# A change to a kernel

A Trainium2 kernel in Tile. Each change is traced through the code before it is run; then its result is given, and at the end why.

## The inputs

From the reference program:

~~~python
D_MODEL = 2048
BATCH = 1
SEQ = 256
DEPTH = 2
A_HEAD_DIM = 128
A_WIDTH = D_MODEL // 2
A_HEADS = A_WIDTH // A_HEAD_DIM
DILATED_BRANCHES = ((128, 1), (512, 4), (2048, 16))
BAND_BLOCK = 128
B_CHANNELS = D_MODEL - A_WIDTH
CONV_WIDTH = 31
C_HEADS = 4
C_V_WIDTH = D_MODEL
C_V_DIM = C_V_WIDTH // C_HEADS
C_QK_DIM = C_V_DIM // 2
C_QK_WIDTH = C_HEADS * C_QK_DIM
C_CHUNK = 64
FFN_HIDDEN = 4 * D_MODEL
DEEPNORM_ALPHA = (2 * DEPTH) ** 0.25
DEEPNORM_BETA = (8 * DEPTH) ** -0.25
LN_EPS = 1e-5
N_EVEN = (DEPTH + 1) // 2
N_ODD = DEPTH // 2
EVEN_IN_WIDTH = 3 * A_WIDTH + 2 * B_CHANNELS
ODD_IN_WIDTH = 2 * C_QK_WIDTH + 2 * C_V_WIDTH + 2 * C_HEADS
kernel_name = "dilated_conv_mlstm_deepnorm_hybrid"
_drawn_inputs = setup_inputs
def setup_inputs(seed: int = 0) -> dict:
    key = jax.random.key(seed)
    ks = iter(jax.random.split(key, 32))
    def nrm(shape, scale):
        return scale * jax.random.normal(next(ks), shape, jnp.float32)
    D = D_MODEL
    x = nrm((BATCH, SEQ, D), 1.0)
    even_col = jnp.ones((EVEN_IN_WIDTH,), jnp.float32).at[2 * A_WIDTH:3 * A_WIDTH].set(DEEPNORM_BETA)
    even_w_in = nrm((N_EVEN, D, EVEN_IN_WIDTH), D ** -0.5) * even_col
    even_conv_w = nrm((N_EVEN, CONV_WIDTH, B_CHANNELS), CONV_WIDTH ** -0.5)
    even_conv_b = nrm((N_EVEN, B_CHANNELS), 0.02)
    even_conv_ln_g = 1.0 + nrm((N_EVEN, B_CHANNELS), 0.05)
    even_conv_ln_b = nrm((N_EVEN, B_CHANNELS), 0.02)
    even_w_out = nrm((N_EVEN, D, D), D ** -0.5 * DEEPNORM_BETA)
    odd_col = jnp.ones((ODD_IN_WIDTH,), jnp.float32).at[2 * C_QK_WIDTH:2 * C_QK_WIDTH + C_V_WIDTH].set(DEEPNORM_BETA)
    odd_w_in = nrm((N_ODD, D, ODD_IN_WIDTH), D ** -0.5) * odd_col
    odd_igate_b = nrm((N_ODD, C_HEADS), 0.1)
    odd_fgate_b = jnp.linspace(3.0, 6.0, C_HEADS, dtype=jnp.float32)[None, :] + nrm((N_ODD, C_HEADS), 0.1)
    odd_norm_g = 1.0 + nrm((N_ODD, C_V_WIDTH), 0.05)
    odd_w_out = nrm((N_ODD, C_V_WIDTH, D), C_V_WIDTH ** -0.5 * DEEPNORM_BETA)
    mix_ln_g = 1.0 + nrm((DEPTH, D), 0.05)
    mix_ln_b = nrm((DEPTH, D), 0.02)
    ffn_w1 = nrm((DEPTH, D, FFN_HIDDEN), D ** -0.5 * DEEPNORM_BETA)
    ffn_w2 = nrm((DEPTH, FFN_HIDDEN, D), FFN_HIDDEN ** -0.5 * DEEPNORM_BETA)
    ffn_ln_g = 1.0 + nrm((DEPTH, D), 0.05)
    ffn_ln_b = nrm((DEPTH, D), 0.02)
    return {"x": x, "even_w_in": even_w_in, "even_conv_w": even_conv_w, "even_conv_b": even_conv_b,
            "even_conv_ln_g": even_conv_ln_g, "even_conv_ln_b": even_conv_ln_b, "even_w_out": even_w_out,
            "odd_w_in": odd_w_in, "odd_igate_b": odd_igate_b, "odd_fgate_b": odd_fgate_b,
            "odd_norm_g": odd_norm_g, "odd_w_out": odd_w_out, "mix_ln_g": mix_ln_g, "mix_ln_b": mix_ln_b,
            "ffn_w1": ffn_w1, "ffn_w2": ffn_w2, "ffn_ln_g": ffn_ln_g, "ffn_ln_b": ffn_ln_b}
def setup_inputs(seed=0):
    import zlib
    import numpy as np
    out = dict(_drawn_inputs(seed))
    spreads = {}
    factors = {'even_conv_b': 8.0,
     'even_conv_ln_g': 6.087,
     'even_conv_ln_b': 8.0,
     'odd_igate_b': 64.0,
     'odd_norm_g': 6.064}
    for name, (base, spread) in spreads.items():
        noise = np.random.default_rng([zlib.crc32(name.encode()), seed]).standard_normal(out[name].shape)
        drawn = base * np.exp(spread * noise) if base else spread * noise
        out[name] = __import__('jax').numpy.asarray(drawn.astype(out[name].dtype))
    for name, factor in factors.items():
        out[name] = (out[name] * factor).astype(out[name].dtype)
    return out
~~~

## The kernel

This version passes the check below.

~~~python
import math
from contextlib import ExitStack
import numpy as np
import concourse.bass as bass
import concourse.tile as tile
from concourse import mybir
from concourse._compat import with_exitstack
FT = mybir.dt.float32
FR = mybir.dt.float32r
I32 = mybir.dt.int32
AF = mybir.ActivationFunctionType
OP = mybir.AluOpType
D = 2048
T = 256
KT = D // 128
DEPTH = 2
ALPHA = float((2 * DEPTH) ** 0.25)
EPS = 1e-5
HID = 4 * D
TAPS = 31
NH = 8
EQ = float(128 ** -0.5)
NBUF = 8
XBUF = 4
RAWBUF = 4
SKEW = 6
HOLD = 4
MAGIC = float(0x5F3759DF - 0x00400000)
TAP_RATE = 2.1
GATE_AT = [64 * (k // 4) + 8 * (k % 4) for k in range(KT)]
GW = 64 * 3 + 24 + 128
class Group:
    def __init__(self, name, w, base, act, pairs):
        self.name, self.w, self.base, self.act, self.pairs = name, w, base, act, pairs
def stage_order(items, head, tail):
    n, d, order = len(items), SKEW, []
    lo = 0
    if head:
        lo = 8
        order += [(t, 0) for t in items[:d]]
        for i in range(lo - d):
            order += [(items[i], 1), (items[d + i], 0)]
        order += [(t, 1) for t in items[lo - d:lo]]
    hi = n - d if tail else n
    order += [(t, tb) for t in items[lo:hi] for tb in (0, 1)]
    return order + [(t, tb) for tb in (0, 1) for t in items[hi:]]
@with_exitstack
def trunk_kernel(ctx, tc, a, out):
    nc = tc.nc
    V, A, PE, SY = nc.vector, nc.scalar, nc.tensor, nc.sync
    const = ctx.enter_context(tc.tile_pool(name="const", bufs=1, side="left"))
    acts = ctx.enter_context(tc.tile_pool(name="acts", bufs=1, side="left"))
    wraw = ctx.enter_context(tc.tile_pool(name="wraw", bufs=RAWBUF, side="left"))
    wsplit = ctx.enter_context(tc.tile_pool(name="wsplit", bufs=NBUF, side="left"))
    stat = ctx.enter_context(tc.tile_pool(name="stat", bufs=4, side="left"))
    psum = ctx.enter_context(tc.tile_pool(name="psum", bufs=2, space=bass.MemoryType.PSUM))
    ctx.enter_context(tc.manual_schedule())
    act = {}
    for n in "AB":
        act[n] = (acts.tile([128, KT, T], FR, name=f"act{n}h"), acts.tile([128, KT, T], FR, name=f"act{n}l"))
    ident = const.tile([128, 128], FT, name="ident")
    ones = const.tile([128, 128], FT, name="ones")
    eps = const.tile([128, 2], FT, name="eps")
    groups = []
    for i, n in enumerate(("u0", "u1", "u2", "u3", "v0", "k0", "q0", "k1", "q1", "v1")):
        groups.append(Group("E" + n, "we_in", i * 8, "A", [(2 * j, 2 * j + 1) for j in range(8)]))
    for half in range(2):
        for n in range(4):
            groups.append(Group(f"EO{half}{n}", "we_out", (half * 4 + n) * 4, "B",
                                [(8 * half + 2 * j, 8 * half + 2 * j + 1) for j in range(4)]))
    full = [(2 * j, 2 * j + 1) for j in range(8)]
    def ffn(layer):
        for c in range(4):
            for n in range(4):
                groups.append(Group(f"F{layer}u{c}{n}", f"w1_{layer}", (c * 4 + n) * 8, "A", full))
            for n in range(4):
                groups.append(Group(f"F{layer}d{c}{n}", f"w2_{layer}", (c * 4 + n) * 8, "B", full))
    ffn(0)
    for i, n in enumerate(("k0", "q0", "v0", "v1", "o0", "o1", "k1", "q1", "v2", "v3", "o2", "o3")):
        groups.append(Group("D" + n, "wo_in", i * 8, "A", full))
    for n in range(4):
        groups.append(Group(f"DO{n}", "wo_out", n * 8, "B", full))
    ffn(1)
    tiles, stages = [], {}
    for g in groups:
        for i in range(len(g.pairs)):
            key = {"E": 0, "F0": 1, "D": 2, "F1": 3}[g.name[:1] if g.name[0] != "F" else g.name[:2]]
            stages.setdefault(key, []).append((g, len(tiles), i))
            tiles.append((g.w, g.base + i))
    steps = []
    for key in range(4):
        steps += stage_order(stages[key], key > 0, True)
    units = []
    last, first_use, start, end, when, seen = {}, {}, {}, {}, {}, {}
    for u, ((g, j, i), tb) in enumerate(steps):
        k = seen.get((g.name, tb), 0)
        seen[g.name, tb] = k + 1
        units.append((g, j, g.pairs[i], tb, k == 0, k == len(g.pairs) - 1))
        start.setdefault(g.name, u)
        first_use.setdefault(j, u)
        last[j] = when[g.name, i, tb] = end[g.name, tb] = u
    hold = set()
    tasks = {}
    def at(u, f, *args):
        tasks.setdefault(u, []).append((f, args))
    raws, hl = {}, {}
    state = {"raw": 0, "split": 0}
    extra = {"pool": None}
    slots = {"base": [], "extra": []}
    def load_one():
        j = state["raw"]
        if j < len(tiles):
            w, i = tiles[j]
            raws[j] = wraw.tile([128, 1024], FT, name="raw")
            if j == 0:
                for c in (slice(0, 512), slice(512, 1024)):
                    SY.dma_start(raws[j][:, c], a[w][i][:, c])
            else:
                SY.dma_start(raws[j], a[w][i])
            state["raw"] += 1
    def split_one(u):
        j = state["split"]
        if j == len(tiles) or (u in hold and first_use[j] > u + HOLD):
            return
        for k, pool, n in (("extra", extra["pool"], XBUF), ("base", wsplit, NBUF)):
            if pool is None:
                continue
            while slots[k] and last[slots[k][0]] < u:
                slots[k].pop(0)
            if len(slots[k]) < n:
                slots[k].append(j)
                break
        else:
            return
        r = raws.pop(j)
        h = pool.tile([128, 1024], FR, name="wh")
        l = pool.tile([128, 1024], FR, name="wl")
        for c in (slice(0, 512), slice(512, 1024)) if j == 0 else (slice(0, 1024),):
            A.activation(h[:, c], r[:, c], AF.Copy)
            V.tensor_tensor(l[:, c], r[:, c], h.bitcast(FT)[:, c], op=OP.subtract)
        hl[j] = (h, l)
        state["split"] += 1
        load_one()
    def open_extra():
        extra["s"] = ExitStack()
        extra["pool"] = extra["s"].enter_context(tc.tile_pool(name="wsplit2", bufs=XBUF, side="right"))
    def stop_extra():
        extra["pool"] = None
    def close_extra():
        extra["s"].close()
        slots["extra"].clear()
    def to_act(name, kt, tp, cols, src=None):
        h, l = act[name]
        A.activation(h[:, kt, cols], tp, AF.Copy)
        V.tensor_tensor(l[:, kt, cols], tp, h.bitcast(FT)[:, kt, cols], op=OP.subtract)
    def transpose4(src, width=4):
        tp = psum.tile([128, 512], FT, name="tp")
        for i in range(width):
            PE.transpose(tp[:, i * 128:(i + 1) * 128], src[:, i * 128:(i + 1) * 128], ident)
        return tp
    def rsqrt(v, n, pool, shape, tag):
        nh = pool.tile(shape, FT, name=tag + "nh")
        yi = pool.tile(shape, I32, name=tag + "yi")
        y = pool.tile(shape, FT, name=tag + "y")
        t = pool.tile(shape, FT, name=tag + "t")
        V.tensor_scalar(nh, v, EPS, -0.5, op0=OP.add, op1=OP.mult)
        V.tensor_scalar(yi, nh.bitcast(I32), 0x7FFFFFFF, 1, op0=OP.bitwise_and, op1=OP.logical_shift_right)
        V.tensor_scalar(y.bitcast(I32), yi, -1.0, MAGIC, op0=OP.mult, op1=OP.add)
        for _ in range(3):
            if n == 1:
                V.scalar_tensor_tensor(t, y, nh, y, op0=OP.mult, op1=OP.mult)
            else:
                V.tensor_tensor(t, y, y, op=OP.mult)
                V.tensor_tensor(t, t, nh, op=OP.mult)
            V.scalar_tensor_tensor(y, t, 1.5, y, op0=OP.add, op1=OP.mult)
        return y
    xh, xl = act["A"]
    def load_x(i):
        r = wraw.tile([128, 1024], FT, name="raw")
        for c in (slice(0, 512), slice(512, 1024)) if i == 0 else (slice(0, 1024),):
            SY.dma_start(r[:, c], a["xt"][i][:, c])
        return r
    def split_x(i, r):
        n = 2 if i == 0 else 4
        for k in range(0, 4, n):
            s = slice(4 * i + k, 4 * i + k + n)
            r3 = r[:, k * T:(k + n) * T].rearrange("p (k t) -> p k t", t=T)
            A.activation(xh[:, s, :], r3, AF.Copy)
            V.tensor_tensor(xl[:, s, :], r3, xh.bitcast(FT)[:, s, :], op=OP.subtract)
    r = load_x(0)
    load_one()
    split_x(0, r)
    for i in range(1, 4):
        r = load_x(i)
        split_one(0)
        load_one()
        split_x(i, r)
        split_one(0)
    while state["raw"] < state["split"] + RAWBUF:
        load_one()
    SY.dma_start(ident, a["ident"])
    V.memset(ones, 1.0 / 1024.0)
    V.memset(eps, EPS)
    def warm(f):
        A.activation(eps[:, 1:2], eps[:, 0:1], f)
    cstack = ctx.enter_context(ExitStack())
    conv_p = cstack.enter_context(tc.tile_pool(name="convp", bufs=1, side="left"))
    astack = ExitStack()
    att_p = astack.enter_context(tc.tile_pool(name="attp", bufs=1, side="right"))
    box = {}
    PAD = TAPS - 1
    hT = conv_p.tile([128, 8, PAD + T], FT, name="hT")
    cv = conv_p.tile([128, 8, T], FT, name="cv")
    cpar = conv_p.tile([128, 8, TAPS + 3], FT, name="cpar")
    def even_consts():
        SY.dma_start(cpar, a["cpar"])
        V.memset(hT[:, :, 0:PAD], 0.0)
    at(0, even_consts)
    def glu(acc, i, tb):
        sg = conv_p.tile([128, 256], FT, name="c1", bufs=4)
        gl = conv_p.tile([128, 256], FT, name="c2", bufs=4)
        A.activation(sg, acc[:, 256:], AF.Sigmoid)
        V.tensor_tensor(gl, acc[:, :256], sg, op=OP.mult)
        box["glu", i, tb] = gl
    def glu_t(i, tb):
        tp = transpose4(box.pop(("glu", i, tb)), 2)
        A.activation(hT[:, 2 * i:2 * i + 2, PAD + tb * 128:PAD + (tb + 1) * 128],
                     tp[:, :256].rearrange("p (c t) -> p c t", t=128), AF.Copy)
    def tap(ct, k):
        w = cpar[:, ct, k:k + 1]
        if k == 0:
            V.tensor_scalar(cv[:, ct, :], hT[:, ct, 0:T], w, cpar[:, ct, TAPS:TAPS + 1],
                            op0=OP.mult, op1=OP.add)
        else:
            V.scalar_tensor_tensor(cv[:, ct, :], hT[:, ct, k:k + T], w, cv[:, ct, :],
                                   op0=OP.mult, op1=OP.add)
    posts = {}
    for i in range(4):
        posts[f"Eu{i}"] = lambda acc, tb, u, i=i: (at(u + 1, glu, acc, i, tb), at(u + 7, glu_t, i, tb))
    pos = 0.0
    for i in range(4):
        pos = max(pos, end[f"Eu{i}", 1] + 9)
        for k in range(TAPS):
            for ct in (2 * i, 2 * i + 1):
                at(int(pos), tap, ct, k)
                pos += 1.0 / TAP_RATE
    conv_end = int(pos) + 1
    def conv_mean():
        m = psum.tile([128, 512], FT, name="sd")
        for ct in range(8):
            PE.matmul(m[:, :T], ones, cv[:, ct, :], start=ct == 0, stop=ct == 7)
        box["cm"] = m
    def conv_center(ct):
        V.tensor_tensor(cv[:, ct, :], cv[:, ct, :], box["cm"][:, :T], op=OP.subtract)
        sq = conv_p.tile([128, T], FT, name="c1", bufs=4)
        A.activation(sq, cv[:, ct, :], AF.Square)
        box["sq", ct] = sq
    def conv_var(ct):
        if ct == 0:
            box["cvar"] = psum.tile([128, 512], FT, name="sd")
        PE.matmul(box["cvar"][:, :T], ones, box.pop(("sq", ct)), start=ct == 0, stop=ct == 7)
    def conv_rstd():
        box["crs"] = rsqrt(box.pop("cvar")[:, :T], 0, conv_p, [128, T], "c")
    def conv_norm(ct):
        dn = conv_p.tile([128, T], FT, name="c2", bufs=4)
        V.tensor_tensor(dn, cv[:, ct, :], box["crs"], op=OP.mult)
        g, b = cpar[:, ct, TAPS + 1:TAPS + 2], cpar[:, ct, TAPS + 2:TAPS + 3]
        sg = conv_p.tile([128, T], FT, name="c1", bufs=4)
        A.activation(sg, dn, AF.Sigmoid, scale=g, bias=b)
        A.activation(dn, dn, AF.Identity, scale=g, bias=b)
        box["cz", ct] = (sg, dn)
    def conv_silu(ct):
        sg, dn = box["cz", ct]
        V.tensor_tensor(sg, sg, dn, op=OP.mult)
        A.activation(act["B"][0][:, 8 + ct, :], sg, AF.Copy)
    def conv_low(ct):
        sg, dn = box.pop(("cz", ct))
        h, l = act["B"]
        V.tensor_tensor(l[:, 8 + ct, :], sg, h.bitcast(FT)[:, 8 + ct, :], op=OP.subtract)
    u = conv_end + 1
    at(u, conv_mean)
    at(u + 1, warm, AF.Sigmoid)
    for ct in range(8):
        at(u + 3 + ct // 4, conv_center, ct)
        at(u + 6 + ct // 2, conv_var, ct)
    at(u + 11, conv_rstd)
    for ct in range(8):
        at(u + 14 + ct, conv_norm, ct)
        at(u + 15 + ct, conv_silu, ct)
        at(u + 16 + ct, conv_low, ct)
    conv_done = u + 24
    assert u + 17 <= start["EO10"], (conv_end, u, start["EO10"])
    qT, kT, vv = {}, {}, {}
    def evac(acc, key, tb, scale):
        s = att_p.tile([128, 512], FT, name="stg", bufs=2)
        A.activation(s, acc, AF.Copy, scale=scale)
        box["stg", key, tb] = s
    def evac_t(key, tb, store, pool, tag):
        tp = transpose4(box.pop(("stg", key, tb)))
        if tb == 0:
            store[key] = pool.tile([128, 4, T], FT, name=tag)
        A.activation(store[key][:, :, tb * 128:(tb + 1) * 128], tp.rearrange("p (c t) -> p c t", t=128), AF.Copy)
    def v_evac(acc, key, tb, pool, store, bufs):
        if tb == 0:
            store[key] = pool.tile([128, 2, 512], FT, name="vv", bufs=bufs)
        A.activation(store[key][:, tb, :], acc, AF.Copy)
    for i in range(2):
        posts[f"Eq{i}"] = lambda acc, tb, u, i=i: (at(u + 1, evac, acc, ("q", i), tb, EQ),
                                                   at(u + 3, evac_t, ("q", i), tb, qT, att_p, "qT"))
        posts[f"Ek{i}"] = lambda acc, tb, u, i=i: (at(u + 1, evac, acc, ("k", i), tb, 1.0),
                                                   at(u + 3, evac_t, ("k", i), tb, kT, att_p, "kT"))
        posts[f"Ev{i}"] = lambda acc, tb, u, i=i: at(u + 1, v_evac, acc, i, tb, att_p, vv, 2)
    def bias_load(h):
        b = att_p.tile([128, 384], FT, name="bias", bufs=2)
        SY.dma_start(b, a["abias"][h])
        box["bias", h] = b
    def scores(h):
        i, j = divmod(h, 4)
        q, k = qT["q", i], kT["k", i]
        s = psum.tile([128, 512], FT, name="sd")
        PE.matmul(s[:, 0:128], q[:, j, 0:128], k[:, j, 0:128], start=True, stop=True)
        PE.matmul(s[:, 128:384], q[:, j, 128:256], k[:, j, 0:256], start=True, stop=True)
        b = box.pop(("bias", h))
        p = att_p.tile([128, 384], FT, name="P", bufs=2)
        nm = stat.tile([128, 2], FT, name="nm")
        sm = stat.tile([128, 2], FT, name="sm")
        rs = stat.tile([128, 2], FT, name="rs")
        for tb, c in ((0, slice(0, 128)), (1, slice(128, 384))):
            V.tensor_tensor_reduce(out=p[:, c], in0=s[:, c], in1=b[:, c], scale=-1.0, scalar=3.0e38,
                                   op0=OP.add, op1=OP.min, accum_out=nm[:, tb:tb + 1])
        for tb, c in ((0, slice(0, 128)), (1, slice(128, 384))):
            A.activation(p[:, c], p[:, c], AF.Exp, scale=-1.0, bias=nm[:, tb:tb + 1], accum_out=sm[:, tb:tb + 1])
        box["P", h] = (p, sm, rs)
    def soft_scale(h):
        p, sm, rs = box["P", h]
        V.reciprocal(rs, sm)
        for tb, c in ((0, slice(0, 128)), (1, slice(128, 384))):
            A.activation(p[:, c], p[:, c], AF.Copy, scale=rs[:, tb:tb + 1])
        box["P", h] = p
    def p_t(h):
        tp = transpose4(box.pop(("P", h)), 3)
        pt = att_p.tile([128, 384], FT, name="PT", bufs=5)
        A.activation(pt[:, 0:256], tp[:, 0:256], AF.Copy)
        A.activation(pt[:, 256:384], tp[:, 256:384], AF.Copy)
        box["PT", h] = pt
    def pv(h):
        i, j = divmod(h, 4)
        pt, v = box.pop(("PT", h)), vv[i]
        o = psum.tile([128, 512], FT, name="sd")
        c = slice(j * 128, (j + 1) * 128)
        PE.matmul(o[:, 0:256], v[:, 0, c], pt[:, 0:256], start=True, stop=False)
        PE.matmul(o[:, 128:256], v[:, 1, c], pt[:, 256:384], start=False, stop=True)
        to_act("B", h, o[:, :T], slice(0, T))
    at(start["Ek0"], warm, AF.Exp)
    u = start["Ek1"] + 5
    for h in range(4):
        at(u + 2 * h - 3, bias_load, h)
        at(u + 2 * h, scores, h)
        at(u + 2 * h + 2, soft_scale, h)
        at(u + 2 * h + 6, p_t, h)
        at(u + 2 * h + 9, pv, h)
    u = start["Ev1"] + 5
    for h in range(4, 8):
        at(u + (h - 4) - 3, bias_load, h)
        at(u + 2 * (h - 4), scores, h)
        at(u + 2 * (h - 4) + 2, soft_scale, h)
        at(u + 2 * (h - 4) + 6, p_t, h)
        at(start["EO00"] + 2 + (h - 4), pv, h)
    res = {}
    rstack = ctx.enter_context(ExitStack())
    fstack = {}
    def open_res():
        astack.close()
        rp = rstack.enter_context(tc.tile_pool(name="resp", bufs=1, side="right"))
        res["x"] = rp.tile([128, 2, D], FT, name="xres")
        for tb in range(2):
            SY.dma_start(res["x"][:, tb, :], a["xres"][tb])
    at(start["EO00"] + 6, open_res)
    def open_ffn(g, b):
        st = ExitStack()
        p = st.enter_context(tc.tile_pool(name="ffnp", bufs=1, side="left"))
        fstack["s"], fstack["p"] = st, p
        load_gb(g, b)
    def load_gb(g, b):
        p = fstack["p"]
        box["g"] = p.tile([128, D], FT, name="gB")
        box["b"] = p.tile([128, D], FT, name="bB")
        for n, t in ((g, box["g"]), (b, box["b"])):
            src = a[n]
            SY.dma_start(t, bass.AP(tensor=src.tensor, offset=src.offset, ap=[[0, 128], [1, D]]))
    def conv_close():
        cstack.close()
        open_extra()
        open_ffn("mg0", "mb0")
    at(conv_done + 1, conv_close)
    stats = {}
    def z_add(acc, n, tb, scale, fin):
        c = res["x"][:, tb, n * 512:(n + 1) * 512]
        if scale:
            V.scalar_tensor_tensor(c, c, ALPHA, acc, op0=OP.mult, op1=OP.add)
        else:
            V.tensor_tensor(c, c, acc, op=OP.add)
        if fin:
            if n == 0:
                stats[tb] = stat.tile([128, 4, 6], FT, name="bns")
            V.bn_stats(out=stats[tb][:, n, :], in_=c)
    def ln_stats(tb):
        mv = stat.tile([128, 2], FT, name="mv")
        sd = stat.tile([128, 1], FT, name="lnsd")
        nh = stat.tile([128, 1], FT, name="lnh")
        y = stat.tile([128, 1], FT, name="lny")
        t = stat.tile([128, 1], FT, name="lnt")
        V.bn_aggr(out=mv, in_=stats[tb])
        A.activation(sd, mv[:, 1:2], AF.Sqrt, bias=eps[:, 0:1])
        V.tensor_scalar(nh, mv[:, 1:2], EPS, -0.5, op0=OP.add, op1=OP.mult)
        V.reciprocal(y, sd)
        V.scalar_tensor_tensor(t, y, nh, y, op0=OP.mult, op1=OP.mult)
        V.scalar_tensor_tensor(y, t, 1.5, y, op0=OP.add, op1=OP.mult)
        box["mean", tb] = mv[:, 0:1]
        box["rstd", tb] = y
    def ln_apply(tb, n):
        s = slice(n * 512, (n + 1) * 512)
        c = res["x"][:, tb, s]
        V.scalar_tensor_tensor(c, c, box["mean", tb], box["g"][:, s], op0=OP.subtract, op1=OP.mult)
        V.scalar_tensor_tensor(c, c, box["rstd", tb], box["b"][:, s], op0=OP.mult, op1=OP.add)
    def ln_t(tb, n):
        tp = transpose4(res["x"][:, tb, n * 512:(n + 1) * 512])
        to_act("A", slice(4 * n, 4 * n + 4), tp.rearrange("p (c t) -> p c t", t=128),
               slice(tb * 128, (tb + 1) * 128))
    def ln_out(tb, n):
        SY.dma_start(out[tb * 128:(tb + 1) * 128, n * 512:(n + 1) * 512], res["x"][:, tb, n * 512:(n + 1) * 512])
    def layer_norm(tb, u, nxt, final=False):
        at(u + 1, ln_stats, tb)
        if final:
            for n in range(4):
                at(u + 2, ln_apply, tb, n)
                at(u + 2, ln_out, tb, n)
            return
        if tb == 0:
            at(u - 1, warm, AF.Sqrt)
            hold.update(range(u, when[nxt, 6, 1]))
        for n in range(4):
            need = when[nxt, 2 * n, tb]
            at(u + 1 + n, ln_apply, tb, n)
            at(max(u + 2 + n, min(u + 4 + 2 * n, need - 1)), ln_t, tb, n)
    def relu2(acc, tb):
        r = fstack["p"].tile([128, 512], FT, name="rl", bufs=3)
        A.activation(r, acc, AF.Relu)
        A.activation(r, r, AF.Square)
        box["rl", tb] = r
    def relu2_t(n, tb):
        tp = transpose4(box.pop(("rl", tb)))
        to_act("B", slice(4 * n, 4 * n + 4), tp.rearrange("p (c t) -> p c t", t=128),
               slice(tb * 128, (tb + 1) * 128))
    for half in range(2):
        for n in range(4):
            def p(acc, tb, u, half=half, n=n):
                at(u + 1, z_add, acc, n, tb, half == 0, half == 1)
                if (half, n) == (1, 3):
                    layer_norm(tb, u, "F0u00")
            posts[f"EO{half}{n}"] = p
    for layer in range(2):
        for c in range(4):
            for n in range(4):
                def p(acc, tb, u, n=n):
                    at(u + 1, relu2, acc, tb)
                    at(u + 4, relu2_t, n, tb)
                posts[f"F{layer}u{c}{n}"] = p
                def p(acc, tb, u, layer=layer, c=c, n=n):
                    at(u + 1, z_add, acc, n, tb, c == 0, c == 3)
                    if (c, n) == (3, 3):
                        layer_norm(tb, u, "Dk0", final=layer == 1)
                posts[f"F{layer}d{c}{n}"] = p
        at(start[f"F{layer}u10"], load_gb, f"fg{layer}", f"fb{layer}")
    odd = {}
    def open_odd():
        fstack["s"].close()
        st = ExitStack()
        odd["s"] = st
        p = odd["p"] = st.enter_context(tc.tile_pool(name="oddp", bufs=1, side="left"))
        odd["gw"] = p.tile([128, GW], FT, name="gw")
        odd["gwh"] = p.tile([128, GW], FR, name="gwh")
        odd["gwl"] = p.tile([128, GW], FR, name="gwl")
        odd["gb"] = p.tile([4, 2], FT, name="gbias")
        odd["sel"] = p.tile([4, 4, 128], FT, name="sel")
        odd["mask"] = p.tile([128, 384], FT, name="mask")
        SY.dma_start(odd["gw"], a["gw"])
        for n in ("gb", "sel", "mask"):
            SY.dma_start(odd[n], a[n])
        A.activation(odd["gwh"], odd["gw"], AF.Copy)
        V.tensor_tensor(odd["gwl"], odd["gw"], odd["gwh"].bitcast(FT), op=OP.subtract)
    at(start["Dk0"], stop_extra)
    at(start["Dk0"] + 15, close_extra)
    at(start["Dk0"] + 15, open_odd)
    def gates(k0):
        if k0 == 0:
            odd["gp"] = psum.tile([128, 512], FT, name="sd")
        o = odd["gp"][:, :T]
        h, l = act["A"]
        for kt in range(k0, k0 + 4):
            w = slice(GATE_AT[kt], GATE_AT[kt] + 128)
            PE.matmul(o, odd["gwh"][:, w], h[:, kt, :], start=kt == 0, stop=False)
            PE.matmul(o, odd["gwh"][:, w], l[:, kt, :], start=False, stop=False)
            PE.matmul(o, odd["gwl"][:, w], h[:, kt, :], start=False, stop=kt == KT - 1)
    def small(n):
        return odd["p"].tile([4, T], FT, name="g_" + n)
    def gates_act():
        ig, z, e, s, zero = small("ig"), small("z"), small("e"), small("s"), small("zero")
        odd["ig"], odd["z"], odd["e"], odd["sp"], odd["zero"] = ig, z, e, s, zero
        V.memset(zero, 0.0)
        A.activation(ig, odd["gp"][0:4, :T], AF.Copy)
        A.activation(z, odd["gp"][32:36, :T], AF.Copy)
        V.tensor_scalar(ig, ig, odd["gb"][:, 0:1], None, op0=OP.add)
        V.tensor_scalar(z, z, odd["gb"][:, 1:2], None, op0=OP.add)
        V.scalar_tensor_tensor(e, z, -1.0, z, op0=OP.mult, op1=OP.max)
        A.activation(e, e, AF.Exp, scale=-1.0)
        A.activation(s, e, AF.Ln, bias=1.0)
    def gates_scan():
        ig, z, e, s, zero = (odd[n] for n in ("ig", "z", "e", "sp", "zero"))
        V.scalar_tensor_tensor(z, z, 0.0, s, op0=OP.min, op1=OP.subtract)
        b, aa, mm, nm = small("b"), small("a"), small("M"), small("nm")
        V.tensor_tensor_scan(b, z, zero, 0.0, op0=OP.add, op1=OP.add)
        V.tensor_tensor(aa, ig, b, op=OP.subtract)
        V.tensor_tensor_scan(mm, aa, zero, 0.0, op0=OP.max, op1=OP.max)
        V.tensor_tensor(nm, b, mm, op=OP.add)
        odd["a"], odd["M"], odd["m"] = aa, mm, nm
    def gates_back():
        tp = psum.tile([128, 512], FT, name="tp")
        for tb in range(2):
            PE.transpose(tp[:, tb * 4:tb * 4 + 4], odd["a"][:, tb * 128:(tb + 1) * 128], ident[0:4, 0:4])
            PE.transpose(tp[:, 8 + tb * 4:8 + tb * 4 + 4], odd["m"][:, tb * 128:(tb + 1) * 128], ident[0:4, 0:4])
        odd["aT"] = odd["p"].tile([128, 8], FT, name="aT")
        odd["em"] = odd["p"].tile([128, 8], FT, name="em")
        V.tensor_copy(odd["aT"], tp[:, 0:8])
        A.activation(odd["em"], tp[:, 8:16], AF.Exp, scale=-1.0)
    def decay(h):
        p = psum.tile([128, 512], FT, name="sd")
        PE.matmul(p[:, 0:256], odd["sel"][:, h, :], odd["M"], start=True, stop=True)
        PE.matmul(p[:, 256:384], odd["sel"][:, h, :], odd["M"][:, 128:256], start=True, stop=True)
        w = odd["p"].tile([128, 384], FT, name="wd", bufs=2)
        V.tensor_tensor(w, odd["mask"], p[:, :384], op=OP.subtract)
        A.activation(w[:, 0:256], w[:, 0:256], AF.Exp, bias=odd["aT"][:, h:h + 1])
        A.activation(w[:, 256:384], w[:, 256:384], AF.Exp, bias=odd["aT"][:, 4 + h:5 + h])
        box["wd", h] = w
    def sqk(h):
        i, j = divmod(h, 2)
        q, k = odd["qT"]["q", i], odd["kT"]["k", i]
        s = psum.tile([128, 512], FT, name="sd")
        for d in range(2):
            PE.matmul(s[:, 0:256], k[:, 2 * j + d, 0:128], q[:, 2 * j + d, :], start=d == 0, stop=d == 1)
        for d in range(2):
            PE.matmul(s[:, 256:384], k[:, 2 * j + d, 128:256], q[:, 2 * j + d, 128:256], start=d == 0, stop=d == 1)
        w = box["wd", h]
        V.tensor_tensor(w, w, s[:, :384], op=OP.mult)
    SW = ((0, slice(0, 128)), (1, slice(128, 256)), (1, slice(256, 384)))
    def den(h):
        w = box["wd", h]
        p = psum.tile([128, 512], FT, name="tp")
        PE.matmul(p[:, 0:1], w[:, 0:128], odd["one"], start=True, stop=True)
        PE.matmul(p[:, 1:2], w[:, 128:256], odd["one"], start=True, stop=False)
        PE.matmul(p[:, 1:2], w[:, 256:384], odd["one"], start=False, stop=True)
        n, r = stat.tile([128, 2], FT, name="dn"), stat.tile([128, 2], FT, name="dr")
        V.tensor_copy(n, p[:, 0:2])
        V.scalar_tensor_tensor(n, n, -1.0, n, op0=OP.mult, op1=OP.max)
        V.tensor_tensor(n, n, odd["em"].rearrange("p (t h) -> p t h", h=4)[:, :, h], op=OP.max)
        V.reciprocal(r, n)
        box["r", h] = r
    def norm_load(h):
        g = odd["p"].tile([128, 512], FT, name="ng", bufs=2)
        src = a["ng"]
        SY.dma_start(g, bass.AP(tensor=src.tensor, offset=src.offset + h * 512, ap=[[0, 128], [1, 512]]))
        box["ng", h] = g
    def num(h, tb):
        w, v = box["wd", h], odd["v"][h]
        p = psum.tile([128, 512], FT, name="sd")
        if tb == 0:
            PE.matmul(p, w[:, 0:128], v[:, 0, :], start=True, stop=True)
        else:
            PE.matmul(p, w[:, 128:256], v[:, 0, :], start=True, stop=False)
            PE.matmul(p, w[:, 256:384], v[:, 1, :], start=False, stop=True)
        bs, mv = stat.tile([128, 6], FT, name="obs"), stat.tile([128, 2], FT, name="omv")
        V.bn_stats(out=bs, in_=p)
        V.bn_aggr(out=mv, in_=bs)
        hn = odd["p"].tile([128, 512], FT, name="hn", bufs=4)
        V.scalar_tensor_tensor(hn, p, mv[:, 0:1], box["ng", h], op0=OP.subtract, op1=OP.mult)
        r = box["r", h][:, tb:tb + 1]
        rv = stat.tile([128, 1], FT, name="orv")
        V.scalar_tensor_tensor(rv, r, mv[:, 1:2], r, op0=OP.mult, op1=OP.mult)
        y = rsqrt(rv, 1, stat, [128, 1], "ln")
        s = stat.tile([128, 1], FT, name="os", bufs=6)
        V.tensor_tensor(s, y, r, op=OP.mult)
        box["hn", h, tb] = (hn, s)
    def gate_out(acc, h, tb):
        sg = odd["p"].tile([128, 512], FT, name="sg", bufs=2)
        A.activation(sg, acc, AF.Sigmoid)
        hn, s = box["hn", h, tb]
        V.scalar_tensor_tensor(hn, hn, s, sg, op0=OP.mult, op1=OP.mult)
    def gate_out_t(h, tb):
        hn, s = box.pop(("hn", h, tb))
        tp = transpose4(hn)
        to_act("B", slice(4 * h, 4 * h + 4), tp.rearrange("p (c t) -> p c t", t=128),
               slice(tb * 128, (tb + 1) * 128))
    odd["qT"], odd["kT"], odd["v"] = {}, {}, {}
    def odd_evac(acc, key, tb, scale):
        s = odd["p"].tile([128, 512], FT, name="stg", bufs=2)
        A.activation(s, acc, AF.Copy, scale=scale)
        box["stg", key, tb] = s
    for i in range(2):
        def p(acc, tb, u, i=i):
            at(u + 1, odd_evac, acc, ("q", i), tb, 1.0 / 16.0)
            at(u + 3, lambda: evac_t(("q", i), tb, odd["qT"], odd["p"], "qT"))
        posts[f"Dq{i}"] = p
        def p(acc, tb, u, i=i):
            d = max(u + 1, start["Dk0"] + 16)
            at(d, odd_evac, acc, ("k", i), tb, 1.0)
            at(d + 2, lambda: evac_t(("k", i), tb, odd["kT"], odd["p"], "kT"))
        posts[f"Dk{i}"] = p
    for h in range(4):
        def p(acc, tb, u, h=h):
            at(u + 1, lambda: v_evac(acc, h, tb, odd["p"], odd["v"], 2))
        posts[f"Dv{h}"] = p
        def p(acc, tb, u, h=h):
            at(u + 1, gate_out, acc, h, tb)
            at(u + 3, gate_out_t, h, tb)
        posts[f"Do{h}"] = p
    def odd_one():
        odd["one"] = odd["p"].tile([128, 1], FT, name="one")
        V.memset(odd["one"], 1.0)
    u = start["Dq0"]
    at(u, odd_one)
    for k in range(4):
        at(u + 3 + k, gates, 4 * k)
    at(u + 7, gates_act)
    at(u + 10, gates_scan)
    at(u + 15, gates_back)
    for i in range(2):
        u = start[f"Dv{2 * i}"]
        for j in range(2):
            h = 2 * i + j
            at(u + 2 + 2 * j, decay, h)
            at(u + 6 + 2 * j, sqk, h)
            at(u + 9 + 2 * j, den, h)
            at(u + 8 + 2 * j, norm_load, h)
            for tb in range(2):
                at(end[f"Dv{h}", 1] + 3 + 2 * tb, num, h, tb)
    def close_odd():
        odd["s"].close()
        open_extra()
        open_ffn("mg1", "mb1")
    at(start["DO0"] + 6, close_odd)
    for n in range(4):
        def p(acc, tb, u, n=n):
            at(u + 1, z_add, acc, n, tb, True, True)
            if n == 3:
                layer_norm(tb, u, "F1u00")
        posts[f"DO{n}"] = p
    accs = {}
    n_units = len(units)
    def run_tasks(u):
        i = 0
        while i < len(tasks.get(u, [])):
            f, args = tasks[u][i]
            f(*args)
            i += 1
    for u, (g, j, kts, tb, fst, lst) in enumerate(units):
        run_tasks(u)
        split_one(u)
        if fst:
            accs[g.name, tb] = psum.tile([128, 512], FT, name="acc", bufs=4)
        acc = accs[g.name, tb]
        h, l = act[g.act]
        wh, wl = hl[j]
        c = slice(tb * 128, (tb + 1) * 128)
        for kk, kt in enumerate(kts):
            w = slice(kk * 512, (kk + 1) * 512)
            s0, s1 = fst and kk == 0, lst and kk == 1
            PE.matmul(acc, h[:, kt, c], wh[:, w], start=s0, stop=False)
            PE.matmul(acc, h[:, kt, c], wl[:, w], start=False, stop=False)
            PE.matmul(acc, l[:, kt, c], wh[:, w], start=False, stop=s1)
        if lst:
            posts[g.name](acc, tb, u)
    for u in range(n_units, n_units + 16):
        run_tasks(u)
    fstack["s"].close()
    close_extra()
def _tiles(w, kpairs=None):
    k, n = w.shape
    t = w.reshape(k // 256, 2, 128, n // 512, 512).transpose(3, 0, 2, 1, 4)
    return np.ascontiguousarray(t).reshape(-1, 128, 1024)
def _bias_table():
    t = np.arange(T)[:, None]
    s = np.arange(T)[None, :]
    d = t - s
    mult = np.zeros((T, T))
    for window, dil in ((128, 1), (512, 4), (2048, 16)):
        mult += (d >= 0) & (d % dil == 0) & (d <= window)
    tab = np.empty((NH, 128, 384), np.float32)
    for h in range(NH):
        slope = 2.0 ** (-8.0 * (h + 1) / NH)
        b = np.where(mult > 0, -slope * d + np.log(np.maximum(mult, 1)), -1e30)
        tab[h, :, :128] = b[:128, :128]
        tab[h, :, 128:] = b[128:, :]
    return tab
def _mask():
    s = np.arange(128)[:, None]
    t = np.arange(256)[None, :]
    m = np.where(s <= t, 0.0, -1e30)
    return np.concatenate([m, m[:, :128]], 1).astype(np.float32)
def kernel(**inputs):
    import concourse.bacc as _bacc
    from concourse.bass_utils import run_bass_kernel_spmd as _run
    i = {k: np.asarray(v) for k, v in inputs.items()}
    x = i["x"].reshape(T, D)
    arr = {}
    arr["ident"] = np.eye(128, dtype=np.float32)
    arr["xt"] = x.T.reshape(4, 4, 128, T).transpose(0, 2, 1, 3).reshape(4, 128, 1024)
    arr["xres"] = x.reshape(2, 128, D)
    w = i["even_w_in"][0]
    q, k, v, ua, ug = (w[:, c * 1024:(c + 1) * 1024] for c in range(5))
    cols = []
    for n in range(4):
        cols += [ua[:, n * 256:(n + 1) * 256], ug[:, n * 256:(n + 1) * 256]]
    cols += [v[:, :512], k[:, :512], q[:, :512], k[:, 512:], q[:, 512:], v[:, 512:]]
    arr["we_in"] = _tiles(np.concatenate(cols, 1))
    w = i["even_w_out"][0]
    arr["we_out"] = np.concatenate([_tiles(w[:1024]), _tiles(w[1024:])], 0)
    par = np.concatenate([i["even_conv_w"][0], i["even_conv_b"], i["even_conv_ln_g"], i["even_conv_ln_b"]], 0)
    arr["cpar"] = par.reshape(TAPS + 3, 8, 128).transpose(2, 1, 0)
    arr["abias"] = _bias_table()
    w = i["odd_w_in"][0]
    q, k, v, o, gt = w[:, :1024], w[:, 1024:2048], w[:, 2048:4096], w[:, 4096:6144], w[:, 6144:]
    cols = [k[:, :512], q[:, :512], v[:, :1024], o[:, :1024], k[:, 512:], q[:, 512:], v[:, 1024:], o[:, 1024:]]
    arr["wo_in"] = _tiles(np.concatenate(cols, 1))
    gw = np.zeros((128, GW), np.float32)
    for n, c in enumerate(GATE_AT):
        gw[:, c:c + 4] = gt[n * 128:(n + 1) * 128, :4]
        gw[:, c + 32:c + 36] = gt[n * 128:(n + 1) * 128, 4:]
    arr["gw"] = gw
    arr["gb"] = np.stack([i["odd_igate_b"][0], i["odd_fgate_b"][0]], 1)
    sel = np.zeros((4, 4, 128), np.float32)
    for h in range(4):
        sel[h, h] = 1.0
    arr["sel"] = sel
    arr["mask"] = _mask()
    arr["ng"] = i["odd_norm_g"][0]
    arr["wo_out"] = _tiles(i["odd_w_out"][0])
    for n in range(DEPTH):
        arr[f"w1_{n}"] = _tiles(i["ffn_w1"][n])
        w2 = i["ffn_w2"][n]
        arr[f"w2_{n}"] = np.concatenate([_tiles(w2[c * 2048:(c + 1) * 2048]) for c in range(4)], 0)
        arr[f"mg{n}"], arr[f"mb{n}"] = i["mix_ln_g"][n], i["mix_ln_b"][n]
        arr[f"fg{n}"], arr[f"fb{n}"] = i["ffn_ln_g"][n], i["ffn_ln_b"][n]
    nc = _bacc.Bacc("TRN2", target_bir_lowering=False, num_devices=1, dynamic_dma_scratch_size=1024)
    arrays, aps = {}, {}
    for n, v in arr.items():
        arrays["in_" + n] = np.ascontiguousarray(v)
        aps[n] = nc.dram_tensor("in_" + n, v.shape, mybir.dt.from_np(v.dtype), kind="ExternalInput").ap()
    out = nc.dram_tensor("out_0", (T, D), FT, kind="ExternalOutput").ap()
    with tile.TileContext(nc) as tc:
        trunk_kernel(tc, aps, out)
    r = _run(nc, [arrays], core_ids=[0])
    return r.results[0]["out_0"].reshape(1, T, D)
~~~

## The check

Each version is built for the chip and then run in the instruction-level simulator with its race detector on. The run must end, and the outputs must be finite and agree with the reference within bounds. A version can fail by a data race, a semaphore race, a deadlock, NaN or inf, wrong values, a read of memory that it has not written, or a refusal by the build. The simulator fills memory that was never written with NaN and refuses most reads of bytes that still belong to an earlier tile. Tile gives a tile its slot at its first write; tiles of one tag take their slots in the order in which the code first writes them, while other ready work may be reordered; a deadlock over slots is found when the kernel is built.

## Change 1, to the kernel above

~~~diff
--- before.py
+++ after.py
@@ -26,7 +26,7 @@
 SKEW = 6
 HOLD = 4
 MAGIC = float(0x5F3759DF - 0x00400000)
-TAP_RATE = 2.1
+TAP_RATE = 1.87
 GATE_AT = [64 * (k // 4) + 8 * (k % 4) for k in range(KT)]
 GW = 64 * 3 + 24 + 128
 class Group:
~~~

### Trace

1. Diff: a single hunk. `TAP_RATE` goes from 2.1 to 1.87, which spaces the `tap` tasks further apart. It moves `conv_end`, the whole conv tail (tags `sd`, `c1`, `c2`, act B kt 8..15), `conv_done` and `conv_close`. No shape, bank width or operand changes.

2. Units. Stage 0 has 80 E tiles and 32 EO tiles, two units each until the last six tiles. Hence `end["Eu0",1]`=15, then 31, 47, 63. `start["Ek1"]`=112, `start["Ev1"]`=144, `start["EO00"]`=160, `start["EO10"]`=192.

3. Taps. `pos` begins at 15+9=24. One i takes 62/1.87=33.16 units, so i=1 starts at 57.2 (floor 40), i=2 at 90.3 (floor 56) and i=3 at 123.5 (floor 72). The end is 24+248/1.87=156.6, so `conv_end`=157 and u=158. In the old version it was 142.1, 143 and u=144. The assertion reads 158+17=175 <= 192 and holds.

4. Are the conv results late for EO10? `conv_low` runs at 174..181 and `conv_done`=182; kt 8 and 9 are first read at 192. Closed by `at(u + 16 + ct, conv_low, ct)`.

5. Pool order. `open_res` runs at 166 and `conv_close` at 183; previously they ran at 166 and 169. The right side still closes `attp`, opens `resp`, then opens `wsplit2`. The first layer-norm use of `gB` comes after EO13 ends at 223, so `load_gb` at 183 precedes it.

6. The new neighbours on `sd` (bufs=2). `conv_mean` is at 158; `conv_center` 0..3 at 161 and 4..7 at 162; `conv_var` 0,1 at 164, 2,3 at 165, and on to 167; `conv_rstd` at 169. `pv` 4..7 now falls at 162, 163, 164, 165. Conv tasks were registered earlier in the code, so they come first within a unit. First-write order is therefore cm, pv4, pv5, cvar, pv6, pv7. Previously it was cm(144), scores4(149), cvar(150), scores5(151).

7. The `c1` tag has four slots. `conv_center` 0..3 fills all four with `sq`. The `A.activation(sq, ...)` for ct=4 at 162 needs sq0 to be released, and its only reader is `conv_var(0)` on PE at 164. Does anything on PE between those points need ScalarE? Weight splits are several tiles ahead, and units 162 and 163 read act B kt 2,3, written near 130. Those close.

8. `sd` slots, by hand. cm sits in one slot and pv4 takes the other, last held by scores7, whose readers are VectorE reduces at 155. cm's last reader is the VectorE subtract of ct=7 at 162, which does not need `sq`, so pv5 at 163 takes cm's slot. Both slots are now held by pv4 and pv5. cvar at 164 needs one back.

9. What frees pv4? `to_act("B", h, o[:, :T], ...)` issues `A.activation(h[:, kt, cols], tp, AF.Copy)` and then a VectorE subtract that reads its result. On ScalarE that copy at 162 stands after the `sq` writes for ct=4..7. The Trainium skill says the ScalarE queue is strict FIFO. In written order the cycle is: sq4 waits for conv_var(0); conv_var(0) waits for an `sd` slot of pv4 or pv5; their ScalarE copies wait behind sq4.

10. Does the old timing have this cycle? Its centers are at 147 and 148, and only scores4 stands before cvar at 150. cm is freed by VectorE, so cvar takes that slot while ScalarE is held. scores4 is read by `V.tensor_tensor_reduce`, not ScalarE. The cycle was absent, so the old pass does not cover this overlap.

11. Could the pv4 copy be placed ahead of sq4 on ScalarE? Ready work of other tags may be reordered in general, which would break the cycle. Here `tc.manual_schedule()` is entered, and its name points to keeping written order per engine; its body is not printed. The old version already lets PE run past a held ScalarE, which per-engine order permits, so it does not demonstrate reordering within ScalarE.

12. Remaining places. pv7 at 165 comes while cvar is live. It would need pv6's slot, just as scores6 needed scores5's before, so this is no extra fault by itself. `c2` and the later `c1` uses in `conv_norm` and `conv_silu` shift as one block with no `sd` use. `PT` has five slots, and heads 4..7 fit.

13. Forecast: values and space look unaffected. The fault met first would be the slot cycle sq4 → conv_var(0) → `sd` → pv4 copy → sq4, found when the kernel is built. The remaining doubt is whether the schedule may lift the pv4 copy over sq4.

Verdict before the run: it deadlocks (chance of passing: 27 in 100).

### Result

The version deadlocked.

~~~text
DeadlockException: Deadlock detected!
Tile raw_2282 (needed by I-2283, InstDMACopy from kernel.py::119) is waiting for a slot of tag 'raw' (without tag= or offset=, a tile's tag is its name) of pool 'wraw' (bufs=4); all of that tag's slots are held by raw_2118, raw_2160, raw_2197, raw_2226.
Tile c1_2262 (needed by I-2263, InstActivation from kernel.py::256) is waiting for a slot of tag 'c1' (without tag= or offset=, a tile's tag is its name) of pool 'convp' (bufs=4); all of that tag's slots are held by c1_2236, c1_2239, c1_2242, c1_2245.
Tile sd_2301 (needed by I-2302, InstMatmult from kernel.py::261) is waiting for a slot of tag 'sd' (without tag= or offset=, a tile's tag is its name) of pool 'psum' (bufs=2); all of that tag's slots are held by sd_2273, sd_2290.
If the tiles on a line above must be live at the same time, raise bufs= for their tag or give some of them another tag.
  line 759, in kernel: with tile.TileContext(nc) as tc:
~~~

## Trying a fix

Steps 7 to 9 found it: `c1_2262` is sq4, `sd_2301` is cvar, held out by `sd_2273` (pv4) and `sd_2290` (pv5). `raw_2282` follows behind the blocked queue. The conv tail must not straddle `pv` 4..7, so it starts after them.

~~~diff
--- before.py
+++ after.py
@@ -278,5 +278,5 @@
         h, l = act["B"]
         V.tensor_tensor(l[:, 8 + ct, :], sg, h.bitcast(FT)[:, 8 + ct, :], op=OP.subtract)
-    u = conv_end + 1
+    u = max(conv_end + 1, start["EO00"] + 6)
     at(u, conv_mean)
     at(u + 1, warm, AF.Sigmoid)
~~~

With u=166, pv7 at 165 precedes `conv_mean`, and its ScalarE copy precedes the first `sq` at 169. Cvar at 172 can therefore take a freed `sd` slot. The last `conv_low` falls at 189, before unit 192, and the assertion reads 183 <= 192. `conv_close` moves to 191. The new risk is mixing with `z_add` from 167 on, which waits for `xres` but for no conv tile, so it weighs little. No space is added. Chance of passing: 90 in 100.

The patched version passed the check.

The pass confirms that a tail starting at unit 166 lifts the slot cycle. The patch cures the fault for the check and was not run on a chip. It keeps 1.87 and gives up the tail's overlap with `pv` 4..7, eight units of slack. "must not straddle `pv` 4..7" is too strong: the old cycle also needs sq4 to lack a `c1` slot. More `c1` slots were not tried.

## Why change 1 failed

A PSUM slot passes on only when its holder's last reader finishes. For `pv` that reader follows a ScalarE copy, and the Trainium skill gives ScalarE a strict FIFO queue. With the written order kept there by `tc.manual_schedule()`, an instruction that stands ahead of that copy and waits for the slot's next user closes a cycle. Before the change, the centres at 147 and 148 had only `scores(4)` between the mean and `conv_var(0)` at 150, so the mean's slot, freed by VectorE, was available.

On a chip. The build stops while the instructions are being ordered, so no program exists and nothing reaches a chip.

The trace in hindsight. The forecast was right and by the real cause. Step 9 decided it, on the first-write order of step 6 and the full slots of steps 7 and 8.

One detail of step 5 is false. EO13 ends at 223 only for tb 1; for tb 0 it ends at 217, and `layer_norm` then puts the first `ln_apply`, which reads `gB`, at 218. The step's conclusion stands, since `load_gb` at 183 still comes first.

Step 11 rested on the name `tc.manual_schedule()`, whose body is not printed. The deadlock settles its doubt for this build: the `pv` copy was not lifted over the waiting square. Step 7's remark that weight splits are "several tiles ahead" was not counted. The trace did not foresee the `raw` line, which is likely a consequence and no separate cycle. It also missed a second cycle in change 1. Step 7 follows only the square of ct=4, and step 12 does not take up the others. The squares of ct=6 and ct=7 wait for `conv_var(2)` and `conv_var(3)` at 165. The matmuls of unit 164 come before those on PE and read act B kt 4, which the `pv(4)` copy behind these squares writes. More `sd` slots alone would leave that cycle. In the patched version the `pv` copies precede the squares, so it is gone too.

To carry over. When a pacing constant moves one task chain across another that shares a PSUM tag, list the tag's first writes in traced order. For each holder, check whether the instruction that frees its slot stands on an in-order engine behind one that waits, directly or through another tile, for the slot's next user. Check the same for every other result that the blocked engine owes: a matmul that reads it may stand before the work that would end the wait.
